# A change to a kernel

A Trainium2 kernel in raw Bass. Each change is traced through the code before it is run; then its result is given, and at the end why.

## The inputs

From the reference program:

~~~python
D_MODEL = 1024
BATCH = 1
SEQ = 256
DEPTH = 2
ATTN_HEADS = 8
ATTN_HEAD_DIM = 64
ATTN_WIDTH = ATTN_HEADS * ATTN_HEAD_DIM
IDX_HEADS = 4
IDX_HEAD_DIM = 64
MAX_TOPK = 256
Q_BLOCK = 128
HGRN_HEADS = 4
HGRN_KEY_DIM = 128
HGRN_VAL_DIM = 128
HGRN_F_WIDTH = HGRN_HEADS * HGRN_KEY_DIM
HGRN_WIDTH = HGRN_HEADS * HGRN_VAL_DIM
HGRN_CHUNK = 64
D_FF = -(-8 * D_MODEL // (3 * 256)) * 256
ROPE_THETA = 10000.0
EPS = 1e-6
IN_WIDTHS = (ATTN_WIDTH, ATTN_WIDTH, ATTN_WIDTH,
             IDX_HEADS * IDX_HEAD_DIM, IDX_HEAD_DIM, IDX_HEADS,
             HGRN_F_WIDTH, HGRN_F_WIDTH, HGRN_WIDTH, HGRN_WIDTH,
             D_MODEL, D_MODEL)
D_IN = sum(IN_WIDTHS)
DEPTH_2 = 1
D_MIX = D_MODEL
ATTN_WIDTH_2 = D_MIX // 2
HEAD_DIM = 64
N_HEADS = ATTN_WIDTH_2 // HEAD_DIM
CONV_WIDTH = D_MIX - ATTN_WIDTH_2
CONV_GROUPS = CONV_WIDTH // HEAD_DIM
CONV_K = 31
D_IN_2 = 3 * ATTN_WIDTH_2 + N_HEADS + 2 * CONV_WIDTH
D_FF_2 = int(math.ceil((8 * D_MODEL / 3) / 256) * 256)
def setup_inputs(seed=0):
    out = dict(first_inputs(seed))
    for name, value in second_inputs(seed + 1).items():
        if name != "x":
            out[name + "_2"] = value
    return out
def setup_inputs(seed=0):
    import zlib
    import numpy as np
    out = dict(_drawn_inputs(seed))
    spreads = {}
    factors = {'norm_mix': 4.07,
     'norm_ffn': 4.4,
     'q_norm': 8.0,
     'k_norm': 8.0,
     'hgrn_norm': 8.0,
     'hgrn_lower_bound': 6.234,
     'conv_b_2': 64.0,
     'conv_ln_g_2': 37.312,
     'conv_ln_b_2': 200.0,
     'mix_pre_g_2': 13.019,
     'mix_post_g_2': 34.224,
     'ffn_pre_g_2': 27.312,
     'ffn_post_g_2': 36.6,
     'ada_b_2': 4.0}
    for name, (base, spread) in spreads.items():
        noise = np.random.default_rng([zlib.crc32(name.encode()), seed]).standard_normal(out[name].shape)
        drawn = base * np.exp(spread * noise) if base else spread * noise
        out[name] = __import__('jax').numpy.asarray(drawn.astype(out[name].dtype))
    for name, factor in factors.items():
        out[name] = (out[name] * factor).astype(out[name].dtype)
    return out
~~~

## The kernel

This version passes the check below. Parts that the changes do not touch are left out, as marked.

~~~python
import math
from contextlib import ExitStack
import numpy as np
import concourse.bass as bass
from concourse import mybir
F32 = mybir.dt.float32
F32R = mybir.dt.float32r
I32 = mybir.dt.int32
U8 = mybir.dt.uint8
ALU = mybir.AluOpType
ACT = mybir.ActivationFunctionType
AX = mybir.AxisListType.X
P = 128
D = 1024
T = 256
NT = T // P
KC = D // P
DH = 64
H = 8
IH = 4
TOPK = 64
RH = 4
CH = 64
FF = 2816
FS = FF // 256
CONV_K = 31
SCALE = DH ** -0.5
EPS = 1e-6
NEG = -1e30
TAKEN = -3e38
LEVELS = (1, 2, 4, 8, 16, 32, 64)
LEVEL_UNITS = (1, 1, 0, 1, 0, 1, 0, 0)
RAW = 6
SPL = 3
UC = 256
COLS = {}
for _name, _n in (("norm_mix", 16), ("norm_ffn", 16), ("hgrn_norm", 2), ("lb", 8), ("mix_pre", 8), ("mix_post", 8),
                  ("ffn_pre", 8), ("ffn_post", 8), ("ada_b", 48), ("conv_b", 4), ("ln_g", 4), ("ln_b", 4),
                  ("c", 8), ("conv_w", 4 * CONV_K), ("b_f", 1)):
    COLS[_name] = (sum(n for _, n in COLS.values()), _n)
NPAR = sum(n for _, n in COLS.values())
CCOLS = {"ident": (0, 128), "vis": (128, 256), "inv": (384, 32), "eps": (416, 1)}
NCON = 417
W_AQ, W_AK, W_AV, W_IQ, W_IK, W_HQ, W_HF, W_HI, W_HG, W_GA, W_GB = (
    0, 512, 1024, 1536, 1792, 1860, 2372, 2884, 3396, 3908, 4932)
IKW = DH + IH
V_Q, V_K, V_V, V_F, V_VAL, V_GATE = 0, 512, 1024, 1536, 1544, 2056
PADW = T + CONV_K - 1
def ffn_units(b):
    out = []
    for i in range(FS):
        out += [("gate", b, i, UC * i, UC), ("up", b, i, FF + UC * i, UC)]
        if i:
            out.append(("down", b, i - 1, 0, 0))
    out.append(("down", b, FS - 1, 0, 0))
    return out
# ... lines 57 to 77 left out
UNITS = plan_units()
U0 = {b: min(n for n, u in enumerate(UNITS) if u[1] == b) for b in range(3)}
UOUT = {b: min(n for n, u in enumerate(UNITS) if u[:2] == ("out", b)) for b in range(3)}
UFF = {b: min(n for n, u in enumerate(UNITS) if u[:2] == ("gate", b)) for b in range(3)}
ADA_LAYER = 12
ADA_STEP = (1, 2, 3, 4, 5, 5, 6, 7, 8, 9, 9, 10)
ADA_AFTER = {UFF[b] + n: ADA_LAYER * b + j for b in range(2)
             for j, n in enumerate((3, 6, 11, 14, 17, 20, 23, 24, 26, 29, 32, 35))}
def dmas_of(m):
    return 2 if UNITS[m][0] == "merge" else 1
LANDED = []
for _m in range(len(UNITS)):
    LANDED.append((LANDED[_m - RAW] if _m >= RAW else 0) + 16 * dmas_of(_m))
def scaled_after(u):
    return u[1] < 2 and (u[2] in ("ix0", "ix1", "aq0", "aq1", "ak0", "ak1") or u[0] in ("gate", "up") and u[2] < 2)
def shifted(u):
    return u[1] == 2 and (u[2] in ("gate0", "val0") or u[0] in ("gate", "up") and u[2] == 0)
def first_half(u):
    return u[0] == "tw" and u[2][-1] == "0"
def evac_engine(u):
    kind, b, name = u[:3]
    if kind == "up":
        return "gu"
    if kind == "merge" or (kind == "out" and b < 2) or (kind == "gate" and scaled_after(u)) or name in ("val0", "val1", "f") or shifted(u):
        return "dve"
    return None if kind == "down" or first_half(u) else "act"
def plan_banks():
    count, bank, last, out = {"act": 0, "dve": 0, "gu": 0}, 0, {}, []
# ... lines 106 to 124 left out
BANKS = plan_banks()
def build(nc, a, out):
    base = (nc.sbuf_base + 31) // 32 * 32
    def at(name, shape, dt, off_kb):
        return nc.alloc_sbuf_tensor_at(name, shape, dt, offset=base + int(off_kb * 1024))[:]
# ... lines 130 to 169 left out
    AT = at("AT", [P, RH, 3, P], F32, 167)
# ... lines 171 to 190 left out
    cv = at("conv_acc", [P, 4, T], F32, 188)
    diag = [at(f"conv_diagonal{j}", [P, P], F32, (194, 155, 148, 124)[j // 8] + 0.5 * (j % 8)) for j in range(CONV_K)]
    yc_h = at("conv_out_hi", [P, 4, T], F32R, 148)
    yc_l = at("conv_out_lo", [P, 4, T], F32R, 155)
# ... lines 195 to 200 left out
    def small(name, shape, dt=F32):
        t = nc.alloc_sbuf_tensor_at(name, shape, dt, offset=top[0])[:]
        top[0] += (int(np.prod(shape[1:])) * (1 if dt == U8 else 4) + 31) // 32 * 32
        return t
# ... lines 205 to 230 left out
    def pc(name, i=0, n=1):
        o = COLS[name][0] + i
        return par[:, o:o + n]
    S = [nc.alloc_psum_tensor(f"stream{i}", [P, 512], F32)[:] for i in range(4)]
    A = [nc.alloc_psum_tensor(f"steps{i}", [P, 512], F32)[:] for i in range(4)]
    sem = nc.alloc_semaphore
    class Event:
        def __init__(self, name, n=1):
            self.sem, self.n, self.seen = sem(name), n, 0
        def at(self, b, i=0):
            return self.sem, b * self.n + i + 1
        def upto(self, b):
            return self.sem, (b + 1) * self.n
    class Lane:
        def __init__(self, name):
            self.sem, self.count, self.last = sem(name), 0, None
        def step(self):
            self.count += 1
            self.last = (self.sem, self.count)
            return self.sem, 1
        def mark(self, event):
            event.seen += 1
            self.last = (event.sem, event.seen)
            return event.sem, 1
# ... lines 255 to 257 left out
    def lo_at(m):
        return split_lo, m + 1
# ... lines 260 to 296 left out
    evac["gu"] = f_gu.sem
    c_diag, c_tap, c_pe = Event("diagonals_set", 4), Event("last_chunk_summed"), Event("last_chunk_set")
    c_rows, v_set = Event("cum_rows_set"), Event("values_set")
    c_f, c_cum, c_conv, c_ms, c_mu, c_cen, c_sq, c_var, c_rs, c_aff, c_act, c_hi, c_lo = (
        Event(n, k) for n, k in (
            ("f_parts", 1), ("cum_set", 1), ("conv_set", 1), ("conv_sum", 1), ("conv_mean", 1),
            ("conv_centred", 1), ("conv_squares", 1), ("conv_var", 1), ("conv_rstd", 1), ("conv_affine", 4),
            ("conv_silu", 4), ("conv_hi_set", 4), ("conv_lo_set", 4)))
    def name_of(m):
        return UNITS[m][2]
    def unit(b, name):
        return next(m for m, u in enumerate(UNITS) if u[1] == b and u[2] == name and u[0] in ("tm", "tw", "fm"))
    def ncols(m):
        return {"down": UC, "merge": UC}.get(UNITS[m][0], UNITS[m][4])
    def held(m):
        return 2048 if UNITS[m][0] in ("down", "merge") else (4 if UNITS[m][0] == "tw" else KC) * ncols(m)
    def bank(m, i=0):
        return S[BANKS[m][0][i]]
    def evacuated(m):
        return evac[evac_engine(UNITS[m])], BANKS[m][2]
    HEAD_ORDER = (0, 2, 1, 3, 4, 6, 5, 7)
    conv_bank = bank(UOUT[2] + 3)
    def logit_bank(B, h):
        c = (h // 2) % 2
        return B[h % 2 + 2 * (h // 4)][:, T * c:T * c + T]
    def pair_bank(i, g):
        return A[2 * ((i + 1) % 2) + g].rearrange("p (c t q) -> p c t q", c=2, t=NT)
    def pair_free(b, i, g):
        if i < 0:
            return r_diag.at(b, g)
        return r_free.at(b, 2 * i + g) if i < 5 else r_copy.at(b, 2 * (i - 5) + g)
    def heads(ap, n):
        return ap.rearrange("p t (h d) -> p t h d", h=n)
    def block_cols(w, b, c, n):
        return w[b].rearrange("(k p) n -> p k n", p=P)[:, :, c:c + n]
    def load_ada(sp, i):
        b, j = i // ADA_LAYER, i % ADA_LAYER
        if j == 0:
            sp.wait_ge(unit_done, UOUT[b])
            sp.wait_ge(*g_lo.at(b, 3))
        if i >= 2:
            sp.wait_ge(ada_summed, i - 1)
        sp.dma_start(ada_raw[i % 2].rearrange("p (k n) -> p k n", n=UC), block_cols(a["ada_w_2"], 0, UC * i, UC))\
            .then_inc(ada_landed[i % 2], 16)
# ... lines 341 to 380 left out
    def _(pe):
        cur = [0]
        def three(dst, w_h, w_l, x_h, x_l, start, stop):
            pe.matmul(dst, w_h, x_h, start=start, stop=False, skip_group_check=True)
            pe.matmul(dst, w_h, x_l, start=False, stop=False, skip_group_check=True)
            return pe.matmul(dst, w_l, x_h, start=False, stop=stop, skip_group_check=True)
        def merge_half(m, half):
            hi = wh[m % SPL].rearrange("p (k n) -> p k n", k=KC)
            lo = wl[m % SPL].rearrange("p (k n) -> p k n", k=KC)
            x_h, x_l = (yh_h, yh_l) if half else (ya_h, ya_l)
            for n in range(2):
                for k in range(4):
                    ws = (slice(None), 4 * half + k, slice(P * n, P * n + P))
                    mm = three(bank(m, half)[:, T * n:T * n + T], hi[ws], lo[ws], x_h[:, k, :], x_l[:, k, :], k == 0, k == 3)
            return mm
        def first_merges(b):
            m = cur[0]
            cur[0] += 2
            pe.wait_ge(*a_lo.upto(b))
            for i in range(2):
                pe.wait_ge(*lo_at(m + i))
                for e, c in BANKS[m + i][1]:
                    pe.wait_ge(evac[e], c)
                merge_half(m + i, 0)
            pe.wait_ge(*r_lo.at(b))
            for i in range(2):
                merge_half(m + i, 1).then_inc(unit_done, 1)
        def stream(count, before=None, between=None):
# ... lines 409 to 427 left out
                def in_order(n_out, n_in):
                    order = [(n, k) for n in range(n_out) for k in range(n_in)]
                    return sorted(order, key=lambda x: x[1] // 2) if by_pair else order
                def ready(k):
                    for x in wait.pop(k, ()):
                        pe.wait_ge(*x)
# ... lines 434 to 480 left out
        def modulation(b):
            if b == 0:
                for e, c in BANKS[ada_unit][1]:
                    pe.wait_ge(evac[e], c)
            pe.wait_ge(ada_summed, ADA_LAYER * (b + 1))
            for j in range(2 * ADA_LAYER):
                mm = pe.matmul(ada_bank[b][:, j:j + 1], ada_sum[:, j // 2, P * (j % 2):P * (j % 2) + P], ones[:, 0:1],
                               start=True, stop=True)
            mm.then_inc(ada_done, 1)
        def norm_sum(ni):
            for j in range(4):
                pe.wait_ge(*n_fold.at(ni, j))
                mm = pe.matmul(A[0][:, 0:T], ones, hn[:, 2 * j, :], start=j == 0, stop=j == 3)
            mm.then_inc(n_ms.sem, 1)
        def square_sum(ni, j):
            pe.wait_ge(*n_sq.at(ni, j))
            for k in (2 * j, 2 * j + 1):
                mm = pe.matmul(A[0][:, 0:T], ones, hn[:, k, :], start=k == 0, stop=k == KC - 1)
            if j == 3:
                mm.then_inc(n_ms.sem, 1)
        def post_sum(i):
            if i:
                pe.wait_ge(*y_copied.at(0, 0))
            for j in range(4):
                pe.wait_ge(*p_fold.at(i, j))
                mm = pe.matmul(A[0][:, 0:T], ones, hn[:, 2 * j, :], start=j == 0, stop=j == 3)
            mm.then_inc(p_ms.sem, 1)
        def normed(ni, pairs=range(4)):
            return {2 * j: [n_lo.at(ni, j)] for j in pairs}
        def gained(ni, pairs=range(4)):
            return {2 * j: [x_lo.at(ni, j)] for j in pairs}
        def transposes(dst_banks, src, ev, chunks):
            for c in range(chunks):
                for t in range(NT):
                    mm = pe.transpose(dst_banks[c // 2][:, T * (c % 2) + P * t:T * (c % 2) + P * t + P],
                                      src[:, t, P * c:P * c + P], ident)
                if c % 2 == 1 or chunks == 1:
                    mm.then_inc(ev.sem, 1)
        def attend(b, qt, free):
            n_s = P * (qt + 1)
            qs = slice(P * qt, P * qt + P)
            B = A
            for x in free:
                pe.wait_ge(*x)
            for n, h in enumerate(HEAD_ORDER):
                if (b, qt, n) == (2, 1, 4):
                    yield
                    pe.wait_ge(*a_lo.at(2, 0))
                o = DH * (h % 2)
                dst = logit_bank(B, h)[:, 0:n_s]
                if b == 2:
                    mm = pe.matmul(dst, qa[0:DH + H, h, qs], ka[0:DH + H, h, 0:n_s], start=True, stop=True)
                else:
                    mm = pe.matmul(dst, qT[o:o + DH, h // 2, qs], kT[o:o + DH, h // 2, 0:n_s], start=True, stop=True)
                if n % 2:
                    mm.then_inc(a_lg.sem, 1)
            yield
            pe.wait_ge(*a_ex.at(b, qt))
            n_t = 0
            for h in range(H):
                for s in range(qt + 1):
                    mm = pe.transpose(B[n_t // 4][:, P * (n_t % 4):P * (n_t % 4) + P], pr[:, h, P * s:P * s + P], ident)
                    n_t += 1
                    if n_t % 4 == 0:
                        mm.then_inc(a_pt.sem, 1)
            yield
            pv = B[2] if qt == 0 else B[0]
            for h in range(H):
                if h % (4 // (qt + 1)) == 0:
                    pe.wait_ge(*a_pte.at(b, (0, 2)[qt] + h // (4 // (qt + 1))))
                for s in range(qt + 1):
                    mm = pe.matmul(pv[:, DH * h:DH * h + DH], prT[:, h, s, :], v[:, s, DH * h:DH * h + DH],
                                   start=s == 0, stop=s == qt)
            mm.then_inc(a_pv.sem, 1)
            yield
            pe.wait_ge(*a_y.at(b, qt))
            dst = B[3] if qt == 0 else B[1]
            for c in range(4):
                mm = pe.transpose(dst[:, P * c:P * c + P], ytm[:, qt, P * c:P * c + P], ident)
            mm.then_inc(a_yt.sem, 1)
            yield
        def last_chunk():
            for e, c in BANKS[UOUT[2] + 3][1]:
                pe.wait_ge(evac[e], c)
            pe.wait_ge(*evacuated(unit(2, "val1")))
            for j in range(CONV_K):
                if j % 8 == 0:
                    if j:
                        yield
                    pe.wait_ge(*c_diag.at(0, j // 8))
                mm = pe.matmul(conv_bank[:, 0:T], diag[j], upad[:, 3, j:j + T], start=j == 0, stop=j == CONV_K - 1)
            mm.then_inc(c_tap.sem, 1)
            yield
        def out_block(m, k, n, x_h, x_l, kk):
            ws = (slice(None), k, slice(P * n, P * n + P))
            hi = wh[m % SPL].rearrange("p (k n) -> p k n", k=KC)
            lo = wl[m % SPL].rearrange("p (k n) -> p k n", k=KC)
            return three(bank(m)[:, T * n:T * n + T], hi[ws], lo[ws], x_h[:, kk, :], x_l[:, kk, :], k == 0 and n == 0,
                         k == KC - 1)
        def first_outs():
            m = cur[0]
            cur[0] += SPL
            pe.wait_ge(*a_lo.upto(2))
            for i in range(SPL):
                pe.wait_ge(*lo_at(m + i))
                for e, c in BANKS[m + i][1]:
                    pe.wait_ge(evac[e], c)
                for n in range(2):
                    for k in range(4):
                        out_block(m + i, k, n, ya_h, ya_l, k)
            for i in range(SPL):
                for k in range(4):
                    if i == 0:
                        pe.wait_ge(*c_lo.at(0, k))
                    for n in range(2):
                        mm = out_block(m + i, 4 + k, n, yc_h, yc_l, k)
                mm.then_inc(unit_done, 1)
# ... lines 598 to 668 left out
            pe.wait_ge(*r_k.at(b))
            pe.wait_ge(*evacuated(unit(b, "hq1")))
            pe.wait_ge(*a_lo.at(b, 1))
            for g in range(2):
                for c in range(2 * g, 2 * g + 2):
                    for t in range(NT):
                        mm = pe.matmul(pair_bank(-1, g)[:, c - 2 * g, t, :], hk[:, c, P * t:P * t + P],
                                       hq[:, c, P * t:P * t + P], start=True, stop=True)
                mm.then_inc(r_lv.sem, 1)
            for i in range(8):
                stream(LEVEL_UNITS[i])
                for g in range(2):
                    pe.wait_ge(*r_m.at(b, 2 * i + g))
                    if i:
                        pe.wait_ge(*pair_free(b, i - 2, g))
                    for c in range(2 * g, 2 * g + 2):
                        for t in range(NT if i < 7 else 1):
                            tq = t if i < 7 else 1
                            mm = pe.matmul(pair_bank(i, g)[:, c - 2 * g, t, :], hk[:, c, P * t:P * t + P],
                                           qp[:, c, P * tq:P * tq + P], start=True, stop=True)
                    mm.then_inc(r_lv.sem, 1)
            stream(1)
            pe.wait_ge(*r_free.upto(b))
            pe.wait_ge(*evacuated(unit(b, "hi1")))
            for c in range(RH):
                if c % 2 == 0:
                    pe.wait_ge(*pair_free(b, 7, c // 2))
                dst = A[2 + c // 2][:, T * (c % 2):T * (c % 2) + T]
                pe.matmul(dst, v[:, 0, P * c:P * c + P], AT[:, c, 0:2, :].rearrange("p n q -> p (n q)"), start=True,
                          stop=False, skip_group_check=True)
                mm = pe.matmul(dst[:, P:T], v[:, 1, P * c:P * c + P], AT[:, c, 2, :], start=False, stop=True,
                               skip_group_check=True)
                if c % 2:
                    mm.then_inc(r_o.sem, 1)
            for i in range(2):
                pe.wait_ge(*r_sq.at(b, i))
                pe.matmul(A[i][:, :], ones, scr[:, 2 * i:2 * i + 2, :].rearrange("p c t -> p (c t)"), start=True,
                          stop=True).then_inc(r_var.sem, 1)
            stream(1)
            first_merges(b)
            stream(2)
            stream(1, {2 * j: [g_lo.at(b, j)] for j in range(4)})
            stream(3)
            feed_forward(b)
        pe.wait_ge(*ones_set.at(0))
        mixer(0)
        mixer(1)
        pe.wait_ge(*sh_lo.at(0))
        stream(1, gained(4))
        norm_sum(4)
        stream(1)
        modulation(1)
        stream(7, normed(4))
        pe.wait_ge(*c_rows.at(0))
        pe.wait_ge(*ada_out.at(0, 1))
        first = attend(2, 0, [evacuated(unit(2, "k1"))])
        second = attend(2, 1, [a_pte.at(2, 1)])
        taps = last_chunk()
        next(first)
        stream(1)
        next(first)
        stream(1)
        next(second)
        pe.wait_ge(*evacuated(unit(2, "v1")))
        next(first)
        next(taps)
        next(first)
        next(taps)
        next(second)
        next(taps)
        next(taps)
        next(second)
        next(second)
        for k in range(4):
            pe.wait_ge(*(c_pe if k == 3 else c_conv).at(0))
            mm = pe.matmul(conv_bank[:, T:2 * T], ones, cv[:, k, :], start=k == 0, stop=k == 3)
        mm.then_inc(c_ms.sem, 1)
        next(second)
        pe.wait_ge(*c_sq.at(0))
        for k in range(4):
            mm = pe.matmul(conv_bank[:, 0:T], ones, scr[:, k, :], start=k == 0, stop=k == 3)
        mm.then_inc(c_var.sem, 1)
        first_outs()
        pe.wait_ge(*c_rs.at(0))
        stream(1)
        post_sum(0)
        feed_forward(2)
        post_sum(1)
    @block.scalar
    def _(act):
        lane = Lane("act_lane")
        cur = [0]
        act.dma_start(par, a["params"]).then_inc(gains_in, 16)
        act.dma_start(con, a["consts"]).then_inc(par_in, 16)
        act.dma_start(posi, a["positions"]).then_inc(par_in, 16)
        act.dma_start(mskf, a["masks"]).then_inc(par_in, 16)
        act.dma_start(gqk.rearrange("p l i d -> p (l i d)"), a["gqk"]).then_inc(par_in, 16)
        def f(out_, in_, func, **kw):
            return act.activation(out_, in_, func, **kw)
        def split(m):
            if m >= len(UNITS):
                return
            act.wait_ge(landed[m % RAW], LANDED[m])
            if m >= SPL:
                act.wait_ge(unit_done, m - SPL + 1)
            n = held(m)
            f(wh[m % SPL][:, 0:n], raw[m % RAW][:, 0:n], ACT.Copy).then_inc(split_hi, 1)
        def step():
            cur[0] += 1
        def split_ahead():
            split(cur[0] - 1 + SPL)
        def tick(n=1):
            for _ in range(n):
                step()
                split_ahead()
        def here():
            return cur[0] - 1
        def emptied():
            lane.last = (evac["act"], BANKS[here()][2])
            return evac["act"], 1
        def unit_in(m=None):
            act.wait_ge(unit_done, (here() if m is None else m) + 1)
        def b2(m):
            return bank(m).rearrange("p (c t) -> p c t", c=2)
        def rstd(dst, src, n, ev_in, ev_out, load=True):
            if load:
                act.preload_act_table_set("natural_log_exp_and_others")
            act.wait_ge(*ev_in)
            f(dst, src, ACT.Ln, scale=1.0 / n, bias=eps[0:dst.shape[0], :]).then_inc(*lane.step())
            act.wait_ge(*lane.last)
            f(dst, dst, ACT.Exp, scale=-0.5).then_inc(*lane.mark(ev_out))
        def shift_hi(i):
            f(xs_h[:, :, T:T + 2], mod[:, 3 * i, :].unsqueeze(2).broadcast_to([P, KC, 2]), ACT.Copy).then_inc(*lane.mark(sh_hi))
        def shifted_in(dst, m, func, event):
            act.wait_ge(*evacuated(m))
            for c in range(2):
                ins = f(dst[:, c, :], dst[:, c, :], func, bias=sbias[:, 0, c:c + 1])
                ins.then_inc(*(lane.mark(event) if c else lane.step()))
        def gained_hi(ni, g, j):
            dst = xg_h if ni < 4 else xs_h[:, :, 0:T]
            for k in (2 * j, 2 * j + 1):
                ins = f(dst[:, k, :], xT[:, k, :], ACT.Copy, scale=g(k))
                ins.then_inc(*(lane.mark(x_hi) if k % 2 else lane.step()))
        def square(ni, j):
            f(hn[:, 2 * j:2 * j + 2, :], xT[:, 2 * j:2 * j + 2, :], ACT.Square).then_inc(*lane.mark(n_sq))
        def normed_hi(ni):
            for j in range(4):
                act.wait_ge(*n_hn.at(ni, j))
                if ni < 4:
                    f(hh[:, 2 * j:2 * j + 2, :], hn[:, 2 * j:2 * j + 2, :], ACT.Copy).then_inc(*lane.mark(n_hi))
                else:
                    for k in (2 * j, 2 * j + 1):
                        ins = f(hh[:, k, :], hn[:, k, :], ACT.Identity, bias=mod[:, 3 * (ni - 4), k:k + 1])
                        ins.then_inc(*(lane.mark(n_hi) if k % 2 else lane.step()))
        def post(i, src):
            for j in range(4):
                ins, ready, ev = src(j)
                if j == 3:
                    act.preload_act_table_set("natural_log_exp_and_others")
                act.wait_ge(*ready)
                f(hn[:, 2 * j:2 * j + 2, :], ins, ACT.Square).then_inc(*lane.mark(p_sq))
# ... lines 830 to 835 left out
        def attend(b, qt):
            n_s = P * (qt + 1)
            B = A
            act.wait_ge(*a_mx.at(b, qt))
            for h in range(H):
                ins = f(pr[:, h, 0:n_s], pr[:, h, 0:n_s], ACT.Exp, scale=SCALE, bias=mx[:, qt, h:h + 1],
                        accum_out=den[:, qt, h:h + 1])
                if h == H - 1:
                    ins.then_inc(*lane.mark(a_ex))
                else:
                    ins.then_inc(*lane.step())
            yield
            n_b = 2 * (qt + 1)
            for i in range(n_b):
                act.wait_ge(*a_pt.at(b, (0, 2)[qt] + i))
                if qt == 0:
                    dst = prT[:, 4 * i:4 * i + 4, 0, :]
                else:
                    dst = prT[:, 2 * i:2 * i + 2, :, :].rearrange("p h s q -> p (h s) q")
                f(dst, B[i].rearrange("p (n q) -> p n q", n=4), ACT.Copy).then_inc(*lane.mark(a_pte))
            yield
            act.wait_ge(*a_yt.at(b, qt))
            src = (B[3] if qt == 0 else B[1]).rearrange("p (c q) -> p c q", c=4)
            f(ya_h[:, :, P * qt:P * qt + P], src, ACT.Copy).then_inc(*lane.mark(a_hi))
            yield
# ... lines 861 to 889 left out
        def wide_evac(dst, c=0):
            for t in range(NT):
                how = dict(scale=rs_t[:, t:t + 1]) if scaled_after(UNITS[here()]) else {}
                ins = f(dst[:, t, :], bank(here(), t)[:, c:c + dst.shape[2]], ACT.Copy, **how)
                ins.then_inc(*(emptied() if t == NT - 1 else lane.step()))
        def mixer(b, x_ready):
# ... lines 896 to 905 left out
            if b:
                split_ahead()
            else:
                split(2)
                act.wait_ge(par_in, 64)
            step()
            split_ahead()
            rstd(rs, A[0][:, 0:T], D, n_ms.at(2 * b), n_rs)
            if b == 0:
# ... lines 915 to 924 left out
            wide_evac(ikw[:, :, 0:IKW], UC)
            split_ahead()
            if b == 0:
                f(cact, pc("c", 0, 8), ACT.Silu).then_inc(*lane.mark(cact_set))
# ... lines 929 to 999 left out
            def evac_copy(dst):
                tick()
                unit_in()
                f(dst, b2(here()), ACT.Copy).then_inc(*emptied())
# ... lines 1004 to 1038 left out
                f(halves[i], halves[i], ACT.Exp, scale=-0.5).then_inc(*lane.mark(r_rs))
            evac_copy(gates.pop(0))
            act.wait_ge(*r_y.at(b))
            f(yh_h, scr, ACT.Copy).then_inc(*lane.mark(r_hi))
            act.wait_ge(*evacuated(unit(b, "gb3")))
            f(gb, gb, ACT.Sigmoid).then_inc(*lane.mark(g_sig))
            for j in range(4):
                tick()
                act.wait_ge(*g_mix.at(b, j))
                f(hh[:, 2 * j:2 * j + 2, :].rearrange("p c t -> p (c t)"), mixa[j % 2], ACT.Copy).then_inc(*lane.mark(g_hi))
            for j in range(4):
                step()
                act.wait_ge(*evacuated(UOUT[b] + j))
                gained_hi(2 * b + 1, lambda k: pc("norm_ffn", 8 * b + k), j)
                split_ahead()
                square(2 * b + 1, j)
            feed_forward(b)
        def qk_rstd(b, i):
            rstd(qss[:, i, :], qss[:, i, :], DH, qk_ss.at(b, i), qk_rs, load=b == 0 and i == 0)
        act.wait_ge(gains_in, 16)
        mixer(0, lambda j: (x_in[j], 16))
        mixer(1, lambda j: x_new.at(0, j))
        act.wait_ge(*gains_set.at(0))
        shift_hi(0)
        for j in range(4):
            act.wait_ge(*x_new.at(1, j))
            gained_hi(4, lambda k: gain[:, 0, k:k + 1], j)
            if j:
                square(4, j - 1)
        square(4, 3)
        split_ahead()
        rstd(rs, A[0][:, 0:T], D, n_ms.at(4), n_rs)
        def diagonals(n):
            for j in range(8 * n, min(8 * n + 8, CONV_K)):
                o = COLS["conv_w"][0] + CONV_K * 3 + j
                ins = f(diag[j], ident, ACT.Copy, scale=par[:, o:o + 1])
                ins.then_inc(*(lane.mark(c_diag) if j in (7, 15, 23, CONV_K - 1) else lane.step()))
        tick()
        normed_hi(4)
        shifted_in(sgate, here(), ACT.Sigmoid, v_sig)
        tick(2)
        act.preload_act_table_set("natural_log_exp_and_others")
        unit_in()
        z = bank(here())[0:8, 0:T]
        bf = pc("b_f")[0:8, :]
        f(lfa, z, ACT.Abs, bias=bf).then_inc(*lane.step())
        act.wait_ge(*lane.last)
        f(lfa, lfa, ACT.Exp, scale=-1.0).then_inc(*lane.step())
        act.wait_ge(*lane.last)
        f(lfa, lfa, ACT.Ln, bias=1.0).then_inc(*lane.mark(c_f))
        tick()
        unit_in()
        act.wait_ge(*v_set.at(0))
        f(sgate, b2(here()), ACT.Sigmoid).then_inc(*emptied())
        tick()
        act.wait_ge(ada_done, 2)
        f(qa[DH:DH + H], ident[DH:DH + H, DH:DH + H].unsqueeze(2).broadcast_to([H, H, T]), ACT.Copy).then_inc(*lane.step())
        act.wait_ge(*c_cum.at(0))
        f(ka[DH:DH + H], lfa.unsqueeze(1).broadcast_to([H, H, T]), ACT.Copy, scale=-1.0 / SCALE).then_inc(*lane.mark(c_rows))
        act.wait_ge(*n_lo.upto(4))
        for i, dst in enumerate((qa, ka)):
            for j in range(2):
                step()
                unit_in()
                for n in range(2):
                    ins = f(dst[0:DH, 4 * j + n:4 * j + 4:2, :], b2(here())[DH * n:DH * n + DH], ACT.Copy)
                    ins.then_inc(*(emptied() if n else lane.step()))
                split_ahead()
                if not (i and j):
                    diagonals(2 * i + j)
        first, second = attend(2, 0), attend(2, 1)
        next(first)
        diagonals(3)
        for j in range(2):
            tick()
            unit_in()
            f(v[:, :, UC * j:UC * j + UC], b2(here()), ACT.Copy).then_inc(*emptied())
            if j == 0:
                next(first)
        next(first)
        next(second)
        act.wait_ge(*c_tap.at(0))
        f(cv[:, 3, :], conv_bank[:, 0:T], ACT.Identity, bias=pc("conv_b", 3)).then_inc(*lane.mark(c_pe))
        next(second)
        act.wait_ge(*c_ms.at(0))
        f(rs, conv_bank[:, T:2 * T], ACT.Copy, scale=1.0 / 512).then_inc(*lane.mark(c_mu))
        next(second)
        act.wait_ge(*c_cen.at(0))
        f(scr, cv, ACT.Square).then_inc(*lane.mark(c_sq))
        act.preload_act_table_set("natural_log_exp_and_others")
        rstd(rs, conv_bank[:, 0:T], 512, c_var.at(0), c_rs)
        for c in range(4):
            act.wait_ge(*c_aff.at(0, c))
            f(cv[:, c, :], cv[:, c, :], ACT.Silu, bias=pc("ln_b", c)).then_inc(*lane.mark(c_act))
            act.wait_ge(*lane.last)
            f(yc_h[:, c, :], cv[:, c, :], ACT.Copy).then_inc(*lane.mark(c_hi))
        post(0, lambda j: (b2(UOUT[2] + j), (unit_done, UOUT[2] + j + 1), (evac["act"], 1)))
        act.wait_ge(*gains_set.at(1))
        shift_hi(1)
        for j in range(4):
            act.wait_ge(*x2_new.at(0, j))
            gained_hi(5, lambda k: gain[:, 1, k:k + 1], j)
            square(5, j)
        tick()
        feed_forward(2)
        post(1, lambda j: (A[j].rearrange("p (c t) -> p c t", c=2),
                           d_part.at(2, j) if j < 3 else (unit_done, len(UNITS)), None))
    @block.vector
    def _(dve):
        lane = Lane("dve_lane")
        cur = [0]
        tt, ts_, stt = dve.tensor_tensor, dve.tensor_scalar, dve.scalar_tensor_tensor
        def split(m):
            if m >= len(UNITS):
                return
            dve.wait_ge(split_hi, m + 1)
            if m >= SPL:
                dve.wait_ge(unit_done, m - SPL + 1)
            n = held(m)
            tt(wl[m % SPL][:, 0:n], raw[m % RAW][:, 0:n], wh[m % SPL][:, 0:n].bitcast(F32), ALU.subtract)\
                .then_inc(split_lo, 1)
            lane.last = lo_at(m)
        def step():
            cur[0] += 1
        def split_ahead():
            split(cur[0] - 1 + SPL)
        def tick(n=1):
            for _ in range(n):
                step()
                split_ahead()
        def here():
            return cur[0] - 1
        def unit_in(m=None):
            dve.wait_ge(unit_done, (here() if m is None else m) + 1)
        def emptied():
            lane.last = (evac["dve"], BANKS[here()][2])
            return evac["dve"], 1
        def fold(j, squares, done):
            dve.wait_ge(*squares)
            tt(hn[:, 2 * j, :], hn[:, 2 * j, :], hn[:, 2 * j + 1, :], ALU.add).then_inc(*lane.mark(done))
        def shift_lo(i):
            dve.wait_ge(*sh_hi.at(i))
            tt(xs_l[:, :, T:T + 2], mod[:, 3 * i, :].unsqueeze(2).broadcast_to([P, KC, 2]),
               xs_h[:, :, T:T + 2].bitcast(F32), ALU.subtract).then_inc(*lane.mark(sh_lo))
        def shifted_evac(dst, i, done):
            unit_in()
            for c in range(2):
                tt(dst[:, c, :], bank(here(), c)[:, 0:T], rs, ALU.mult).then_inc(*lane.step())
            for c in range(2):
                ins = dve.tensor_copy(sbias[:, i, c:c + 1], bank(here(), c)[:, T:T + 1])
                ins.then_inc(*(emptied() if c and done else lane.step()))
        def gained_lo(ni, g, j):
            hi, lo = (xg_h, xg_l) if ni < 4 else (xs_h[:, :, 0:T], xs_l[:, :, 0:T])
            dve.wait_ge(*x_hi.at(ni, j))
            for k in (2 * j, 2 * j + 1):
                ins = stt(lo[:, k, :], xT[:, k, :], g(k), hi[:, k, :].bitcast(F32), ALU.mult, ALU.subtract)
                ins.then_inc(*(lane.mark(x_lo) if k % 2 else lane.step()))
        def squares_folded(ni, pairs=range(4)):
            for j in pairs:
                fold(j, n_sq.at(ni, j), n_fold)
        def scaled_evac(dst):
            unit_in()
            tt(dst, bank(here()).rearrange("p (c t) -> p c t", c=2), rs.unsqueeze(1).broadcast_to([P, 2, T]), ALU.mult)\
                .then_inc(*emptied())
        def normalise(ni, g, shift=None):
            def low(j):
                dve.wait_ge(*n_hi.at(ni, j))
                if shift:
                    for k in (2 * j, 2 * j + 1):
                        ins = stt(hl[:, k, :], hn[:, k, :], shift(k), hh[:, k, :].bitcast(F32), ALU.add, ALU.subtract)
                        ins.then_inc(*(lane.mark(n_lo) if k % 2 else lane.step()))
                    return
                tt(hl[:, 2 * j:2 * j + 2, :], hn[:, 2 * j:2 * j + 2, :], hh[:, 2 * j:2 * j + 2, :].bitcast(F32),
                   ALU.subtract).then_inc(*lane.mark(n_lo))
# ... lines 1213 to 1219 left out
        def modulation(b):
            n = 2 * ADA_LAYER
            dve.wait_ge(ada_done, b + 1)
            flat = mod.rearrange("p j c -> p (j c)")[:, n * b:n * b + n]
            tt(flat, ada_bank[b][:, 0:n], pc("ada_b", n * b, n), ALU.add).then_inc(*lane.mark(ada_out))
        def rotate(x, n, cos, sin):
            xs, rt = heads(x, n), heads(rot[:, :, 0:n * DH], n)
            c = cos.unsqueeze(2).broadcast_to([P, NT, n, DH])
            s = sin.unsqueeze(2).broadcast_to([P, NT, n, DH])
            tt(rt[:, :, :, 0:32], xs[:, :, :, 32:64], s[:, :, :, 0:32], ALU.mult).then_inc(*lane.step())
            tt(rt[:, :, :, 32:64], xs[:, :, :, 0:32], s[:, :, :, 32:64], ALU.mult).then_inc(*lane.step())
            dve.wait_ge(*lane.last)
            tt(xs, xs, c, ALU.mult).then_inc(*lane.step())
            dve.wait_ge(*lane.last)
            return xs, rt
        def qk(b, i, x):
            dve.wait_ge(*qk_sq.at(b, i))
            dve.tensor_reduce(qss[:, i, :], qsq.rearrange("p t (h d) -> p (t h) d", h=H), AX, ALU.add).then_inc(*lane.mark(qk_ss))
            xs, rt = rotate(x, H, tcos[:, i], tsin[:, i])
            tt(x, x, rot, ALU.add).then_inc(*lane.step())
            dve.wait_ge(*qk_rs.at(b, i))
            dve.wait_ge(*lane.last)
            x3 = x.rearrange("p t (h d) -> p (t h) d", h=H)
            tt(x3, x3, qss[:, i, :].unsqueeze(2).broadcast_to([P, NT * H, DH]), ALU.mult).then_inc(*lane.mark(qk_rot))
# ... lines 1244 to 1272 left out
        def attend(b, qt, bias):
            n_s = P * (qt + 1)
            B = A
            if qt:
                dve.wait_ge(*a_pt.at(b, 1))
            for n, h in enumerate(HEAD_ORDER):
                if (b, qt, n) == (2, 1, 4):
                    yield
                if n % 2 == 0:
                    dve.wait_ge(*a_lg.at(b, 4 * qt + n // 2))
                dve.tensor_tensor_reduce(pr[:, h, 0:n_s], logit_bank(B, h)[:, 0:n_s], bias,
                                            1.0, TAKEN, ALU.add, ALU.max, mx[:, qt, h:h + 1]).then_inc(*lane.step())
            dve.wait_ge(*lane.last)
            ts_(mx[:, qt, :], mx[:, qt, :], -SCALE, None, ALU.mult).then_inc(*lane.mark(a_mx))
            yield
            dve.wait_ge(*a_ex.at(b, qt))
            dve.reciprocal(den[:, qt, :], den[:, qt, :]).then_inc(*lane.step())
            dve.wait_ge(*lane.last)
            dve.wait_ge(*a_pv.at(b, qt))
            pv = B[2] if qt == 0 else B[0]
            tt(ytm[:, qt, :].rearrange("p (h d) -> p h d", h=H), pv.rearrange("p (h d) -> p h d", h=H),
                      den[:, qt, :].unsqueeze(2).broadcast_to([P, H, DH]), ALU.mult).then_inc(*lane.mark(a_y))
            yield
            dve.wait_ge(*a_hi.at(b, qt))
            src = (B[3] if qt == 0 else B[1]).rearrange("p (c q) -> p c q", c=4)
            qs = slice(P * qt, P * qt + P)
            tt(ya_l[:, :, qs], src, ya_h[:, :, qs].bitcast(F32), ALU.subtract).then_inc(*lane.mark(a_lo))
            yield
        def halves(ap, h):
            v_ = ap.rearrange("p c (n two h) -> p c n two h", two=2, h=h)
            return v_[:, :, :, 0, :], v_[:, :, :, 1, :]
        def longer_blocks(i):
            first, second = halves(blk[i], 1)
            tt(blk[i + 1].unsqueeze(3), first, second, ALU.mult).then_inc(*lane.step())
        def longer_decay(b, i, g):
            h = 2 ** i
            gs = slice(2 * g, 2 * g + 2)
            first, second = halves(blk[i][:, gs, :], 1)
            q2 = halves(qp[:, gs, :], h)[1]
            k1 = halves(hk[:, gs, :], h)[0]
            shape = [P, 2, T // (2 * h), h]
            dve.wait_ge(*r_lv.at(b, 2 + 2 * i + g))
            tt(q2, q2, first.broadcast_to(shape), ALU.mult).then_inc(*lane.step())
            tt(k1, k1, second.broadcast_to(shape), ALU.mult).then_inc(*lane.mark(r_m))
        def take(b, i, g):
            dve.wait_ge(*r_lv.at(b, 2 + 2 * i + g))
            dve.wait_ge(*pair_free(b, i - 1, g))
            mask = msk[:, i, :].unsqueeze(1).unsqueeze(1).broadcast_to([P, 2, NT, P])
            dve.copy_predicated(AT[:, 2 * g:2 * g + 2, 0:3:2, :], mask, pair_bank(i, g)).then_inc(*lane.mark(r_free))
        def sum_ada(i):
            dve.wait_ge(ada_landed[i % 2], 16 * (i // 2 + 1))
            w = ada_raw[i % 2].rearrange("p (k n) -> p k n", n=UC)
            acc = ada_sum[:, i % ADA_LAYER, :]
            ts_(acc, w[:, 0, :], cact[:, 0:1], None, ALU.mult).then_inc(*lane.step())
            for k in range(1, KC):
                dve.wait_ge(*lane.last)
                ins = stt(acc, w[:, k, :], cact[:, k:k + 1], acc, ALU.mult, ALU.add)
                ins.then_inc(*(lane.step() if k < KC - 1 else (ada_summed, 1)))
        def feed_forward(b):
# ... lines 1332 to 1335 left out
            for i in range(FS):
# ... lines 1337 to 1339 left out
                if shift:
                    dve.wait_ge(*n_rs.at(5))
                    shifted_evac(sg[i].rearrange("p (c t) -> p c t", c=2), 0, True)
                    normalise(5, lambda k: gain[:, 1, k:k + 1], lambda k: mod[:, 3, k:k + 1])
                split_ahead()
                if late:
                    if i == 0:
# ... lines 1347 to 1383 left out
        def mixer(b):
# ... lines 1385 to 1410 left out
            dve.wait_ge(*lane.last)
            split_ahead()
            normalise(2 * b, lambda k: pc("norm_mix", 8 * b + k))
            if b == 0:
# ... lines 1415 to 1492 left out
            for j in range(4):
# ... lines 1494 to 1504 left out
                tt(hl[:, gs, :].rearrange("p c t -> p (c t)"), mixa[j % 2],
                          hh[:, gs, :].rearrange("p c t -> p (c t)").bitcast(F32), ALU.subtract).then_inc(*lane.mark(g_lo))
                split_ahead()
            for j in range(4):
                step()
# ... lines 1510 to 1512 left out
                gained_lo(2 * b + 1, lambda k: pc("norm_ffn", 8 * b + k), j)
                split_ahead()
            squares_folded(2 * b + 1)
            feed_forward(b)
# ... lines 1517 to 1529 left out
            squares_folded(2 * b + 2)
            split_ahead()
        def post(i, g):
            dve.wait_ge(*p_rs.at(i))
            for c in range(KC):
                if c % 2 == 0 and c:
                    dve.wait_ge(*lane.last)
                stt(ytmp[:, c % 2, :], y2[:, c, :], g(c), rs, ALU.mult, ALU.mult).then_inc(*lane.step())
                if c % 2:
                    dve.wait_ge(*lane.last)
                    x = xT[:, c - 1:c + 1, :]
                    tt(x, x, ytmp, ALU.add).then_inc(*lane.mark(x2_new))
                    if i == 0 and c > 1:
                        gained_lo(5, lambda k: gain[:, 1, k:k + 1], c // 2 - 1)
# ... lines 1544 to 1594 left out
        def setup_tables():
            dve.wait_ge(*rope_trig.at(0))
            dve.tensor_copy(cosT[:, :, 32:64], cosT[:, :, 0:32]).then_inc(*lane.step())
            ts_(sinT[:, :, 0:32], sinT[:, :, 32:64], -1.0, None, ALU.mult).then_inc(*lane.step())
            dve.wait_ge(*lane.last)
        dve.memset(ones, 1.0).then_inc(*lane.mark(ones_set))
        dve.wait_ge(gains_in, 16)
        mixer(0)
        mixer(1)
        step()
        dve.wait_ge(*n_rs.at(4))
        shifted_evac(sgate, 0, True)
        normalise(4, lambda k: gain[:, 0, k:k + 1], lambda k: mod[:, 0, k:k + 1])
        split_ahead()
        dve.memset(upad[:, :, 0:CONV_K - 1], 0.0).then_inc(*lane.step())
        ts_(vis, vis, -NEG, None, ALU.add).then_inc(*lane.step())
        def conv(taps, chunks):
            for j in taps:
                for c in chunks:
                    o = COLS["conv_w"][0] + CONV_K * c + j
                    w, src = par[:, o:o + 1], upad[:, c, j:j + T]
                    if j == 0:
                        ts_(cv[:, c, :], src, w, pc("conv_b", c), ALU.mult, ALU.add).then_inc(*lane.step())
                    else:
                        dve.wait_ge(lane.sem, lane.count + 1 - len(chunks))
                        ins = stt(cv[:, c, :], src, w, cv[:, c, :], ALU.mult, ALU.add)
                        ins.then_inc(*(lane.mark(c_conv) if j == CONV_K - 1 and c == 2 else lane.step()))
        step()
        shifted_evac(cv[:, 2:4, :], 1, True)
        dve.wait_ge(*lane.last)
        dve.wait_ge(*v_sig.at(0))
        for c in range(2):
            ins = stt(upad[:, c, CONV_K - 1:PADW], cv[:, 2 + c, :], sbias[:, 1, c:c + 1], sgate[:, c, :], ALU.add, ALU.mult)
            ins.then_inc(*(lane.mark(v_set) if c else lane.step()))
        dve.wait_ge(*lane.last)
        conv(range(0, 1), (0, 1))
        split_ahead()
        conv(range(1, 7), (0, 1))
        modulation(1)
        dve.wait_ge(*lane.last)
        ts_(gain[:, 1, :], mod[:, 4, :], 1.0, None, ALU.add).then_inc(*lane.step())
        tt(gain[:, 2, :], mod[:, 2, :], pc("mix_post", 0, 8), ALU.mult).then_inc(*lane.step())
        tt(gain[:, 3, :], mod[:, 5, :], pc("ffn_post", 0, 8), ALU.mult).then_inc(*lane.step())
        dve.wait_ge(*lane.last)
        tt(gain[:, 1, :], gain[:, 1, :], pc("ffn_pre", 0, 8), ALU.mult).then_inc(*lane.mark(gains_set))
        tick()
        unit_in()
        m = here()
        dve.wait_ge(*c_f.at(0))
        ts_(lfm, bank(m)[0:8, 0:T], pc("b_f")[0:8, :], 0.0, ALU.add, ALU.min).then_inc(*emptied())
        dve.wait_ge(*lane.last)
        tt(lfm, lfm, lfa, ALU.subtract).then_inc(*lane.step())
        dve.wait_ge(*lane.last)
        for t in range(NT):
            s = slice(P * t, P * t + P)
            dve.tensor_tensor_scan(lfa[:, s], ones[0:8, :], lfm[:, s], lfa[:, P * t - 1:P * t] if t else 0.0,
                                      ALU.mult, ALU.add).then_inc(*(lane.mark(c_cum) if t else lane.step()))
            dve.wait_ge(*lane.last)
        conv(range(7, 10), (0, 1))
        tick()
        conv(range(10, 16), (0, 1))
        tick()
        unit_in()
        dve.wait_ge(*evacuated(here() - 1))
        tt(upad[:, 2:4, CONV_K - 1:PADW], bank(here()).rearrange("p (c t) -> p c t", c=2), sgate, ALU.mult)\
            .then_inc(*emptied())
        conv(range(16, 20), (0, 1))
        tick()
        conv(range(20, 24), (0, 1))
        tick()
        conv(range(24, 28), (0, 1))
        tick()
        conv(range(28, CONV_K), (0, 1))
        tick()
        conv(range(0, 4), (2,))
        first, second = (attend(2, qt, vis[:, T - P * (qt + 1):T]) for qt in range(NT))
        next(first)
        conv(range(4, 8), (2,))
        tick()
        conv(range(8, 14), (2,))
        next(second)
        next(first)
        tick()
        conv(range(14, 20), (2,))
        next(first)
        conv(range(20, 24), (2,))
        next(second)
        conv(range(24, CONV_K), (2,))
        next(second)
        dve.wait_ge(*c_mu.at(0))
        dve.wait_ge(*c_pe.at(0))
        tt(cv, cv, rs.unsqueeze(1).broadcast_to([P, 4, T]), ALU.subtract).then_inc(*lane.mark(c_cen))
        next(second)
        dve.wait_ge(*c_rs.at(0))
        for c in range(4):
            stt(cv[:, c, :], cv[:, c, :], pc("ln_g", c), rs, ALU.mult, ALU.mult).then_inc(*lane.mark(c_aff))
        for c in range(4):
            dve.wait_ge(*c_hi.at(0, c))
            tt(yc_l[:, c, :], cv[:, c, :], yc_h[:, c, :].bitcast(F32), ALU.subtract).then_inc(*lane.mark(c_lo))
        for j in range(4):
            if j < 3:
                tick()
            fold(j, p_sq.at(0, j), p_fold)
        shift_lo(1)
        post(0, lambda c: gain[:, 2, c:c + 1])
        gained_lo(5, lambda k: gain[:, 1, k:k + 1], 3)
        tick()
        feed_forward(2)
        for j in range(4):
            fold(j, p_sq.at(1, j), p_fold)
        post(1, lambda c: gain[:, 3, c:c + 1])
    ctx.close()
def _params(i):
    def cols(x):
        return np.ascontiguousarray(x).reshape(-1, P).T
    conv = np.concatenate([np.ascontiguousarray(i["conv_w_2"][0]).T.reshape(4, P, CONV_K)[c] for c in range(4)], axis=1)
    b_f = np.zeros((P, 1), np.float32)
    b_f[0:H, 0] = i["b_f_2"][0]
    parts = [cols(i[n]) for n in ("norm_mix", "norm_ffn", "hgrn_norm", "hgrn_lower_bound", "mix_pre_g_2",
                                  "mix_post_g_2", "ffn_pre_g_2", "ffn_post_g_2", "ada_b_2", "conv_b_2",
                                  "conv_ln_g_2", "conv_ln_b_2", "c_2")]
    return np.ascontiguousarray(np.concatenate(parts + [conv, b_f], axis=1))
def _constants():
    con = np.zeros((P, NCON), np.float32)
    con[:, 0:P] = np.eye(P)
    q, s = np.arange(P)[:, None], np.arange(P)[None, :]
    con[:, 128:256] = NEG
    con[:, 256:384] = np.where(s <= q, NEG, 2 * NEG)
    con[:, 384:416] = (10000.0 ** (-np.arange(0, DH, 2) / DH)).astype(np.float32)
    con[:, 416] = EPS
    masks = np.zeros((P, len(LEVELS), P), np.float32)
    for n, h in enumerate(LEVELS):
        key, query = q, s
        masks[:, n, :] = (key // (2 * h) == query // (2 * h)) & (key // h % 2 == 0) & (query // h % 2 == 1)
    return con, masks.reshape(P, -1)
_WEIGHTS = ["w_in", "w_proj_attn", "w_proj_hgrn", "w_out", "w_ffn_in", "w_ffn_out", "w_in_2", "w_o_2",
            "w_ffn_in_2", "w_ffn_out_2", "ada_w_2"]
def kernel(**inputs):
    from concourse import bacc
    from concourse.bass_utils import run_bass_kernel_spmd
    i = {k: np.asarray(x) for k, x in inputs.items()}
    con, masks = _constants()
    gqk = np.stack([i["q_norm"], i["k_norm"]], axis=1).reshape(1, -1)
    arrays = {
        "x": np.ascontiguousarray(i["x"][0].T),
        "params": _params(i),
        "consts": con,
        "masks": masks,
        "positions": np.ascontiguousarray(i["positions"].reshape(NT, P).T),
        "gqk": np.ascontiguousarray(np.broadcast_to(gqk, (P, gqk.shape[1]))),
    }
    for name in _WEIGHTS:
        arrays[name] = np.ascontiguousarray(i[name])
    nc = bacc.Bacc("TRN2", target_bir_lowering=False, num_devices=1)
    aps = {k: nc.dram_tensor("in_" + k, x.shape, mybir.dt.from_np(x.dtype), kind="ExternalInput").ap()
           for k, x in arrays.items()}
    out = nc.dram_tensor("out", (D, T), F32, kind="ExternalOutput").ap()
    build(nc, aps, out)
    r = run_bass_kernel_spmd(nc, [{"in_" + k: x for k, x in arrays.items()}], core_ids=[0])
    return np.ascontiguousarray(r.results[0]["out"].T)[None]
~~~

## The check

Each version is built for the chip and then run in the instruction-level simulator with its race detector on. The run must end, and the outputs must be finite and agree with the reference within bounds. A version can fail by a data race, a semaphore race, a deadlock, NaN or inf, wrong values, a read of memory that it has not written, or a refusal by the build. The simulator fills memory that was never written with NaN and refuses most reads of bytes that still belong to an earlier tile.

## Change 1, to the kernel above

~~~diff
--- before.py
+++ after.py
@@ -738,7 +738,6 @@
         next(taps)
         next(taps)
         next(second)
-        next(second)
         for k in range(4):
             pe.wait_ge(*(c_pe if k == 3 else c_conv).at(0))
             mm = pe.matmul(conv_bank[:, T:2 * T], ones, cv[:, k, :], start=k == 0, stop=k == 3)
@@ -748,6 +747,7 @@
         for k in range(4):
             mm = pe.matmul(conv_bank[:, 0:T], ones, scr[:, k, :], start=k == 0, stop=k == 3)
         mm.then_inc(c_var.sem, 1)
+        next(second)
         first_outs()
         pe.wait_ge(*c_rs.at(0))
         stream(1)
@@ -1108,13 +1108,14 @@
                     diagonals(2 * i + j)
         first, second = attend(2, 0), attend(2, 1)
         next(first)
-        diagonals(3)
         for j in range(2):
-            tick()
+            step()
             unit_in()
             f(v[:, :, UC * j:UC * j + UC], b2(here()), ACT.Copy).then_inc(*emptied())
             if j == 0:
                 next(first)
+                diagonals(3)
+            split_ahead()
         next(first)
         next(second)
         act.wait_ge(*c_tap.at(0))
@@ -1122,11 +1123,10 @@
         next(second)
         act.wait_ge(*c_ms.at(0))
         f(rs, conv_bank[:, T:2 * T], ACT.Copy, scale=1.0 / 512).then_inc(*lane.mark(c_mu))
-        next(second)
         act.wait_ge(*c_cen.at(0))
         f(scr, cv, ACT.Square).then_inc(*lane.mark(c_sq))
-        act.preload_act_table_set("natural_log_exp_and_others")
         rstd(rs, conv_bank[:, 0:T], 512, c_var.at(0), c_rs)
+        next(second)
         for c in range(4):
             act.wait_ge(*c_aff.at(0, c))
             f(cv[:, c, :], cv[:, c, :], ACT.Silu, bias=pc("ln_b", c)).then_inc(*lane.mark(c_act))
@@ -1664,26 +1664,27 @@
         tick()
         conv(range(24, 28), (0, 1))
         tick()
-        conv(range(28, CONV_K), (0, 1))
-        tick()
-        conv(range(0, 4), (2,))
         first, second = (attend(2, qt, vis[:, T - P * (qt + 1):T]) for qt in range(NT))
         next(first)
-        conv(range(4, 8), (2,))
-        tick()
-        conv(range(8, 14), (2,))
+        conv(range(28, CONV_K), (0, 1))
+        conv(range(0, 18), (2,))
         next(second)
         next(first)
-        tick()
-        conv(range(14, 20), (2,))
+        conv(range(18, 22), (2,))
         next(first)
-        conv(range(20, 24), (2,))
+        conv(range(22, 26), (2,))
         next(second)
-        conv(range(24, CONV_K), (2,))
-        next(second)
+        conv(range(26, CONV_K), (2,))
+        step()
+        split_ahead()
+        step()
+        split_ahead()
+        step()
         dve.wait_ge(*c_mu.at(0))
         dve.wait_ge(*c_pe.at(0))
         tt(cv, cv, rs.unsqueeze(1).broadcast_to([P, 4, T]), ALU.subtract).then_inc(*lane.mark(c_cen))
+        split_ahead()
+        next(second)
         next(second)
         dve.wait_ge(*c_rs.at(0))
         for c in range(4):
~~~

### Trace

1. The hunks in diff order.
   - PE, first hunk: one `next(second)` leaves its place before the `c_ms` matmuls.
   - PE, second hunk: one `next(second)` is put after `c_var`. Touched: A banks, `conv_bank`, `a_pv`, `a_yt`.
   - ACT, v loop: `diagonals(3)` moves after the v0 evacuation and `next(first)`, and `tick()` becomes `step()` with a later `split_ahead()`.
   - ACT, tail: `next(second)` moves from before `c_cen` to after `rstd`, and one explicit table preload goes.
   - DVE: three ticks move behind the convolution, taps are regrouped, and the last two `next(second)` calls follow centring. Touched: `wl`, `split_lo`, `cv`, `pr`, `ytm`, `ya_l`.

2. Unit numbers, with U = U0[2]. PE streams 1+1+7 units, U to U+8, with k1 = U+8. Then v0 = U+9 and v1 = U+10, and `first_outs` takes U+11 to U+13. On DVE the gate0 step has here = U and splits U+3. The later ticks reach here = U+7 and split U+10 after `conv(range(24, 28), (0, 1))`. The removed ticks split U+11, U+12 and U+13. The new text has `step(); split_ahead()` twice and then `step()` with a later `split_ahead()`, so the same three are split and here ends at U+10 as before. The post loop still continues at U+11.

3. Can PE want a low half that DVE now makes too late? `stream(1)` for v0 and v1 needs U+9 and U+10, both made before the moved block. U+11 to U+13 are wanted only by `first_outs`, which also needs `a_lo.upto(2)`. DVE produces that in its last `next(second)`, after all three splits. No new circle appears there.

4. ACT's high halves. U+11 is made in the qa/ka loop (here = U+8). In the v loop the first trip makes U+12 after v0 is evacuated and the second makes U+13 after v1. `split` waits `unit_done` for U+9 and U+10 respectively, and `unit_in()` has already waited for those. DVE's `split_hi` waits for 11, 12 and 13 are therefore met by instructions that ACT reaches before `c_tap`. Their landings reuse raw slots of U+5 to U+7, whose low halves come in unmoved ticks; the load code is left out and is not guessed at.

5. Generator stages. PE qt=0 has logits, transposes, pv, yt; qt=1 has an extra yield at n == 4, so five stages. DVE qt=0 has three stages and qt=1 four. ACT has three each. Count after the change: PE second gets 1, 2, 3, then 4 (after `c_ms`), then 5 (after `c_var`). DVE second gets 1, 2, 3, 4. ACT second gets 1, 2, 3. No stage is lost.

6. First part of the wait chain. DVE `next(first)` takes `a_lg` 0 to 3 and gives `a_mx`. ACT exponentiates. PE runs v0 and the transposes, ACT evacuates v0 and copies the two transposed banks, then writes `diagonals(3)`. PE runs v1 and starts `second`, which waits `a_pte.at(2, 1)`, already given by ACT. DVE's `next(second)` gets those logits, and `next(first)` gets `a_pv` from PE after `evacuated(v1)`. Then a_y, yt, `a_hi` and `a_lo(2,0)` follow, which releases PE's logits 4 to 7. PE's fourth tap group waits `c_diag.at(0, 3)`; ACT's diagonals precede ACT's wait on `a_yt`, so this closes.

7. Second part. DVE `next(second)` gives `a_mx(2,1)`; ACT exponentiates; PE transposes into A[0..3]. ACT passes `c_tap`, writes `c_pe`, and copies four banks. PE's `c_ms` matmuls need `c_conv` (DVE tap 30 of chunk 2) and `c_pe`; both come without pv. ACT copies `rs` and gives `c_mu`. DVE, past splits U+11 and U+12, centres and gives `c_cen`. PE meanwhile does pv, waiting `a_pte` 2 to 5, then `c_sq`. ACT squares without needing `a_yt` now. PE gives `c_var`, ACT gives `c_rs`, PE waits `a_y(2,1)`.

8. Is that `a_y` reachable? DVE after centring does split U+13, then `a_ex`, `a_pv(2,1)`, then a_y. PE issued pv before `c_sq`. Yes. PE then transposes into A[1], ACT (after `rstd`) writes `ya_h`, and DVE writes `ya_l`, then waits `c_rs`, already given. Had ACT kept its third stage before the square, PE's fifth stage behind `c_sq` would have closed a circle; both were moved together, so the suspicion fails.

9. PSUM. pv(qt=1) writes A[0]; its first head waits `a_pte.at(2, 2)`, ACT's read of A[0]. yt writes A[1] after `a_y`, with ACT's read of A[1] covered by the later `a_pte` waits. `conv_bank` upper half is read by ACT for `rs`, and PE rewrites the lower half only after `c_sq`, which follows `c_cen` and so `c_mu`. ACT's Ln reads it after `c_var` while PE works in A banks; `stream(1)` for out 3 still waits `c_rs`. The Trainium skill warns that `first_mm` clears a whole bank's bits; no group is open across that clear.

10. `conv` waits. With chunks (0,1) the wait is `count - 1`. The attend steps now lie between taps 27 and 28, adding eight lane steps, so the earlier taps are covered. Chunk 2 tap 0 has no wait: its source `upad[:, 2:4]` was written many DVE instructions earlier. Is that write finished? Lane waits since then name later DVE instructions, and the Trainium skill gives VectorE a strict FIFO queue. `tt(upad[:, 2:4...` increments evac; PE's `last_chunk` waits on it, but chunk 2 may start earlier. The attend's `a_lg` wait closes it if PE has passed it. More directly, `emptied()` set `lane.last`, and the following instructions carry lane counts reached before taps 17 onward may issue. The last such wait covers tap 29, far behind the write; the Trainium skill also says one intervening DVE op removes the stale read. Tap 1 then waits `lane.count`, covering tap 0.

11. `cv` and `rs`. Centring follows `c_mu`, hence PE's reads of `cv`. The second write of `rs` follows `c_var`, hence DVE's read. `c_conv` is marked once, at tap 30, c == 2, still in `range(26, CONV_K)`.

12. The new overlap: pv (reading `prT`, `v`) and a_y (writing `ytm`) now run beside writes of `rs`, centred `cv` and `scr`. `cv` lies at 188 to 192 KB by its line; the offsets of `scr`, `prT`, `v` and `ytm` are in omitted lines, so overlap is not decided here. The fourth diagonal group at 124 KB is written later than before and read by the same taps, so its live range only shrinks.

13. The removed preload: `rstd` with default `load=True` issues the same preload itself before Ln, after the square.

14. Weighing: all printed waits close, with no lost stage or split. The riskiest new access is the write of `scr` beside pv, undecided by placement; the riskiest new order is PE's last transpose after `c_sq`, closed by ACT's `c_cen` wait preceding its `next(second)`. The forecast is that the version passes, with an unseen SBUF overlap as the main alternative.

Verdict before the run: it passes the check (chance of passing: 80 in 100).

### Result

The version failed with a data race.

~~~text
PsumBankConflict: PSUM bank conflict (core 0): Activation READ(stream0) and the earlier PE WRITE(stream0) both use PSUM bank 0, partitions 0-31, and nothing orders them: the earlier instruction is PE instruction #6781 and engine Activation is only synchronized with PE instructions through #6763.
Prior Instruction I-7903 :  PE Matmult wait:S[conv_set]>=1 out=[dt.float32@stream0_set+256:[[512, 128], [1, 256]]] in=[dt.float32@conv_acc_129_set+256:[[1024, 128], [1, 256]], dt.float32@ones_172_set:[[128, 128], [1, 128]]] start_tensor_calc=False stop_tensor_calc=False tile_size=(128, 128) tile_position=(0, 0) 
Current Instruction I-10972 : ACT Activation wait:S[last_chunk_summed]>=1 out=[dt.float32@conv_acc_129_set+768:[[1024, 128], [1, 256]]] in=[dt.float32@stream0_set:[[512, 128], [1, 256]], dt.float32@params_168_set+125:[[267, 128], [1, 1]], 1, 0] func=ActivationFunctionType.Identity  update:S[last_chunk_set]++1
~~~

## Trying a fix

ACT's `Identity`, which waits `last_chunk_summed`, reads the lower half of `conv_bank` (`stream0`). The earlier PE write, #6781, is a `c_ms` matmul into the upper half; its `conv_acc` offset 256 makes it k = 1. ACT is synchronized with PE only through #6763. Different columns still share PSUM bank 0. The loop asks for `c_pe` only at k == 3, so k = 0 to 2 may write during ACT's read. Formerly the removed `next(second)` ran pv first: its `a_pte` waits follow ACT's `c_pe` in ACT's order and covered the read. A repair can put ACT's read before the first `c_ms` matmul. Waiting `c_pe` before the loop does that and keeps pv moved. The later `c_var` writes already follow `c_mu` through `c_cen` and `c_sq`.

~~~diff
--- before.py
+++ after.py
@@ -739,6 +739,7 @@
         next(taps)
         next(second)
+        pe.wait_ge(*c_pe.at(0))
+        pe.wait_ge(*c_conv.at(0))
         for k in range(4):
-            pe.wait_ge(*(c_pe if k == 3 else c_conv).at(0))
             mm = pe.matmul(conv_bank[:, T:2 * T], ones, cv[:, k, :], start=k == 0, stop=k == 3)
         mm.then_inc(c_ms.sem, 1)
~~~

All four `c_ms` writes now follow ACT's read of the bank. No circle arises: ACT needs `a_mx` and `c_tap` for `c_pe`, and DVE gives `c_conv` without pv, so both waits are met before PE's fourth stage. No count or allocation changes. The remaining risk is a fault hidden behind this one, chiefly `scr` written beside pv or `ytm` if their unprinted placements overlap. A pass is the likelier outcome. Chance of passing: 82 in 100.

The patched version passed the check.

The run confirms that the bank conflict is gone and that no second fault stood behind it in this check, the `scr` placement included; the patched version was not run on a chip. The patch cures the fault: it orders the first `c_ms` write after ACT's read. It gives up only the start of matmuls k = 0 to 2 ahead of `c_pe`, the overlap that the bank does not allow.

## Why change 1 failed

The deciding rule is in the message and in the Trainium skill's page on PSUM: two engines in one bank and quadrant collide even at disjoint columns. There the chip raises an error and colliding reads mostly return wrong data, so a chip whose accesses overlap is harmed (not run).

The trace in hindsight. Step 7 went wrong: "PE's `c_ms` matmuls need `c_conv` (DVE tap 30 of chunk 2) and `c_pe`; both come without pv." It asked only whether the waits arrive and never which matmul carries which.

Step 9 walked `conv_bank` but paired only ACT's `rs` copy and Ln with PE, leaving out the Identity read of `conv_bank[:, 0:T]`. Step 5 had already noted stage 4 "(after `c_ms`)"; listing the waits that moved with it would have exposed the lost order.

Step 14's "all printed waits close" is true for deadlock and does not answer the race. Its forecast of a pass was wrong, and so was its choice of the `scr` write as the riskiest new access: that was the early `c_ms` write. The counts in steps 2, 4 and 5 hold on recount.

To carry over. When a stage is moved past other work on one engine, list the waits it carried and check every pair of accesses that relied on them, including another engine's accesses to other columns of the same PSUM bank and quadrant. In a loop whose wait depends on the index, check every iteration that may run before the wait against the other engines' reads and writes.
